# A change to a kernel

A Trainium2 kernel in Tile. Each change is traced through the code before it is run; then its result is given, and at the end why.

## The inputs

From the reference program:

~~~python
D_MODEL = 1024
BATCH = 1
SEQ = 512
DEPTH = 2
HEAD_DIM = 64
N_SB_HEADS = 12
SB_WIDTH = N_SB_HEADS * HEAD_DIM
N_MEM_HEADS = 4
MEM_WIDTH = N_MEM_HEADS * HEAD_DIM
MEM_TOKENS = 256
MIX_WIDTH = SB_WIDTH + MEM_WIDTH
POOL_WINDOWS = (2, 4, 8, 16)
N_POOL_GROUPS = len(POOL_WINDOWS)
POOL_WIDTH = SB_WIDTH
POOL_GROUP = POOL_WIDTH // N_POOL_GROUPS
D_FF = -(-8 * D_MODEL // (3 * 256)) * 256
SB_BLOCK = 128
N_A_LAYERS = DEPTH // 2
N_B_LAYERS = DEPTH - N_A_LAYERS
EPS = 1e-6
kernel_name = "yoco_pool_stickbreak_hybrid"
_drawn_inputs = setup_inputs
def setup_inputs(seed: int = 0) -> dict:
    key = jax.random.key(seed)
    ks = jax.random.split(key, 24)
    f32 = jnp.float32
    out_gain = (2.0 * DEPTH) ** -0.5
    def w(k, shape, fan_in, gain=1.0):
        return jax.random.normal(k, shape, f32) * (gain * fan_in ** -0.5)
    def g(k, shape):
        return 1.0 + 0.05 * jax.random.normal(k, shape, f32)
    na, nb = N_A_LAYERS, N_B_LAYERS
    return {
        "x": jax.random.normal(ks[0], (BATCH, SEQ, D_MODEL), f32),
        "mem": jax.random.normal(ks[1], (BATCH, MEM_TOKENS, D_MODEL), f32),
        "mem_norm": g(ks[2], (D_MODEL,)),
        "a_norm_mix": g(ks[3], (na, D_MODEL)),
        "a_w_in": w(ks[4], (na, D_MODEL, MIX_WIDTH), D_MODEL),
        "a_w_group": w(ks[5], (na, N_POOL_GROUPS, POOL_GROUP, POOL_GROUP), POOL_GROUP),
        "a_scale": g(ks[6], (na, POOL_WIDTH)),
        "a_w_mem_kv": w(ks[7], (na, D_MODEL, 2 * MEM_WIDTH), D_MODEL),
        "a_w_out": w(ks[8], (na, MIX_WIDTH, D_MODEL), MIX_WIDTH, out_gain),
        "a_norm_ffn": g(ks[9], (na, D_MODEL)),
        "a_w_gu": w(ks[10], (na, D_MODEL, 2 * D_FF), D_MODEL),
        "a_w_down": w(ks[11], (na, D_FF, D_MODEL), D_FF, out_gain),
        "kv_norm": g(ks[12], (D_MODEL,)),
        "w_kv": w(ks[13], (D_MODEL, 2 * SB_WIDTH), D_MODEL),
        "b_norm_mix": g(ks[14], (nb, D_MODEL)),
        "b_w_q": w(ks[15], (nb, D_MODEL, MIX_WIDTH), D_MODEL),
        "b_w_mem_kv": w(ks[16], (nb, D_MODEL, 2 * MEM_WIDTH), D_MODEL),
        "b_w_out": w(ks[17], (nb, MIX_WIDTH, D_MODEL), MIX_WIDTH, out_gain),
        "b_norm_ffn": g(ks[18], (nb, D_MODEL)),
        "b_w_gu": w(ks[19], (nb, D_MODEL, 2 * D_FF), D_MODEL),
        "b_w_down": w(ks[20], (nb, D_FF, D_MODEL), D_FF, out_gain),
        "final_norm": g(ks[21], (D_MODEL,)),
    }
def setup_inputs(seed=0):
    import zlib
    import numpy as np
    out = dict(_drawn_inputs(seed))
    spreads = {}
    factors = {'mem_norm': 8.0,
     'a_norm_mix': 3.14,
     'a_scale': 2.838,
     'a_norm_ffn': 2.81,
     'kv_norm': 4.167,
     'b_norm_mix': 8.0,
     'b_norm_ffn': 3.206}
    for name, (base, spread) in spreads.items():
        noise = np.random.default_rng([zlib.crc32(name.encode()), seed]).standard_normal(out[name].shape)
        drawn = base * np.exp(spread * noise) if base else spread * noise
        out[name] = __import__('jax').numpy.asarray(drawn.astype(out[name].dtype))
    for name, factor in factors.items():
        out[name] = (out[name] * factor).astype(out[name].dtype)
    return out
~~~

## The kernel

This version passes the check below.

~~~python
from collections import deque
from contextlib import ExitStack
import numpy as np
import concourse.bass as bass
import concourse.tile as tile
from concourse import mybir
from concourse.masks import make_identity
from concourse._compat import with_exitstack
F32 = mybir.dt.float32
F32R = mybir.dt.float32r
AF = mybir.ActivationFunctionType
ALU = mybir.AluOpType
AX = mybir.AxisListType
PSUM = bass.MemoryType.PSUM
P = 128
S = 512
D = 1024
KD = D // P
M = 256
FF = 2816
NJ = FF // P
PARTS = {
    "a": [((0, 8), [(0, 8)]), ((8, 16), [(8, 16)]), ((16, 22), [(16, 22)])],
    "b": [((0, 8), [(0, 8)]), ((8, 16), [(8, 16)]), ((16, 22), [(16, 18)])],
}
LAST = (18, 22)
EPS = 1e-6
SCALE = 0.125
G_MEM, G_AMIX, G_AFFN, G_KV, G_BMIX, G_BFFN, G_FIN = range(7)
WINDOWS = (2, 4, 8, 16)
IN_GROUPS = [(0, 1, 2, 3), (6, 7, 4, 5)]
OUT_PARTS = {"a": [(0, 1, 2, 3, 4, 5, 6, 7)], "b": [(6, 7, 0, 1, 2), (3, 4, 5)]}
NRAW = 4
SLOTS = {"xs": 16, "hm": 16, "kq": 8, "v": 8, "k2": 12, "hl": 4, "wt": 8, "nb": 3, "at": 4, "ev": 3, "ss": 1, "rb": 3}
TAG_OF = {}
for _tag, _names in {
    "xs": "xh xl",
    "hm": "hh hl mixh mixl memh meml v4_a_mem kb",
    "kq": "y xin qs kda",
    "v": "vs kdb v4_b_mem",
    "k2": "x kh kl ph pl",
    "hl": "hk kf qkf qh ql",
    "wt": "pt be u s pf sg xg",
    "nb": "nb it g1 u1 sq bc o",
    "at": "ath atl sql",
    "ev": "tb om ob memraw",
    "ss": "ssq",
    "rb": "rb ssm",
}.items():
    for _n in _names.split():
        TAG_OF[_n] = _tag
WHOLE = 8
NACC = 4
STAGGER = 2
AHEAD = 2
WARM = 20
M_W, M_T, M_AV, M_EVAC, M_MIX, M_POOL = (1.39, 0.87, 0.42, 0.64, 2.75, 0.44)
T_DMA = 1.9
COST = {
    "act": ("act", 0.12, 8.3e-4),
    "acts": ("act", 0.2, 8.3e-4),
    "exp": ("act", 0.33, 8.3e-4),
    "dve": ("dve", 0.065, 1.04e-3),
    "stt": ("dve", 0.13, 1.04e-3),
    "scan": ("dve", 0.05, 2.1e-3),
    "copy": ("sp", 0.63, 0.0),
}
SPACE = {'mem': 3.69, 'sb': 0.66}
ROOM = {'mem': 5, 'sb': 7}
AT_ROOM = 2
POOL_LEAD = 1.32
MAN_A = True
MAN_B = True
QKV_GROUPS = [[('q', 6), ('q', 7), ('q', 0), ('q', 1)], [('k', 0), ('k', 1), ('v', 0)], [('q', 2), ('q', 3), ('q', 4), ('q', 5)], [('k', 2), ('k', 3), ('v', 1)], [('k', 4), ('k', 5), ('v', 2)]]
def _plan():
    k8 = list(range(KD))
    def ffn(l, g):
        out = []
        for (j0, j1), downs in PARTS[l]:
            for _ in range(j0, j1, 2):
                out.append((f"{l}_gu", k8, [(0, 512, g)]))
            for d0, d1 in downs:
                out += [(f"{l}_down", list(range(d0, d1)), None)] * 2
        if l == "b":
            out.append(("b_last", list(range(*LAST)) * 2, None))
        return out
    def out(l):
        return [(f"{l}_out", list(ks), None) for ks in OUT_PARTS[l] for _ in range(2)]
    plan = []
    for l in "ab":
        plan += [("a_in", k8, [(0, 512, G_AMIX)]), (f"{l}_mem", k8, [(0, 512, G_MEM)])]
    plan += [("a_group", list(range(6)), None)]
    plan += out("a")
    plan += ffn("a", G_AFFN)
    for gi, tiles in enumerate(QKV_GROUPS):
        cuts, c = [], 0
        for t, _ in tiles:
            end, g = c + (M if t == "v" else P), G_BMIX if t == "q" else G_KV
            cuts.append((cuts.pop()[0], end, g) if cuts and cuts[-1][2] == g else (c, end, g))
            c = end
        plan.append((f"b_qkv{gi}", k8, cuts))
    plan += out("b")
    plan += ffn("b", G_BFFN)
    return plan
PLAN = _plan()
class Net:
    def __init__(self, ctx, tc, a, out):
        self.ctx, self.tc, self.nc, self.a, self.out = ctx, tc, tc.nc, a, out
        nc = self.nc
        self.const = ctx.enter_context(tc.tile_pool(name="const", bufs=1))
        self.wp = ctx.enter_context(tc.tile_pool(name="wp", bufs=4))
        self.tp = ctx.enter_context(tc.tile_pool(name="tp", bufs=1))
        self.pp = ctx.enter_context(tc.tile_pool(name="pp", bufs=1, space=PSUM))
        self.turn = 0
        self.now = 0.0
        self.when = {}
        self.free = {"act": 0.0, "dve": 0.0, "sp": 0.0}
        self.sides = ()
        self.banks = [0.0] * (8 - NACC)
        self.accs = deque([0.0] * NACC)
        self.gains = self.const.tile([P, 7 * KD + 6], F32, name="gains")
        nc.scalar.dma_start(self.gains, a["gains"])
        self.ident = self.const.tile([P, P], F32, name="ident")
        make_identity(nc, self.ident)
        self.ones = self.const.tile([P, 1], F32, name="ones")
        nc.gpsimd.memset(self.ones, 1.0)
        self.mhalf = self.const.tile([P, 4], F32, name="mhalf")
        nc.gpsimd.memset(self.mhalf, -0.5)
        warm = self.ps("warm")
        for i in range(WARM):
            nc.tensor.transpose(warm[:, (i % 4) * P:(i % 4 + 1) * P], self.ident, self.ident)
        self.feed, self.ahead = self.bricks(), []
        self.xh = [None] * KD
        self.xl = [None] * KD
    def t(self, name, dtype=F32, cols=S):
        tag = TAG_OF[name]
        return self.tp.tile([P, cols], dtype, tag=tag, name=name, bufs=SLOTS[tag])
    def small(self, name, cols):
        return self.tp.tile([P, 4], F32, tag=name, name=name, bufs=4)[:, :cols]
    def ps(self, name, tag="at"):
        return self.pp.tile([P, S], F32, tag=tag, name=name, bufs=NACC if tag == "acc" else 8 - NACC)
    def any_ps(self, name):
        self.turn = (self.turn + 1) % 8
        return self.ps(name, "acc" if self.turn < NACC else "at")
    def gain(self, g, k):
        return self.gains[:, g * KD + k:g * KD + k + 1]
    def ascale(self, n):
        return self.gains[:, 7 * KD + n:7 * KD + n + 1]
    def bricks(self):
        at, chunk = {}, {}
        for name, ks, gains in PLAN:
            w = self.a[name]
            _, _, cb, cols = w.shape
            for k in ks:
                i = at.get(name, 0)
                at[name] = i + 1
                c, b = divmod(i, cb)
                if b == 0:
                    t = self.wp.tile([P, cb, cols], F32, tag="wraw", name=f"wr_{name}_{c}", bufs=NRAW)
                    if i == 0 and name == "a_in":
                        for j in range(cb):
                            self.nc.sync.dma_start(t[:, j, :], w[c, :, j, :])
                            if j == 0:
                                self.first()
                    else:
                        self.nc.sync.dma_start(t, w[c])
                    chunk[name] = t
                yield name, self.wsplit(chunk[name][:, b, :], k, gains, name == "b_last")
    def next_brick(self, name):
        while len(self.ahead) <= AHEAD:
            nxt = next(self.feed, None)
            if nxt is None:
                break
            self.ahead.append(nxt)
        got, parts = self.ahead.pop(0)
        assert got == name
        return parts
    def wsplit(self, w, k, gains=None, stays=False):
        nc = self.nc
        cols = w.shape[-1]
        self.chain([("act", cols), ("dve", cols)] if gains is None else [("acts", cols), ("stt", cols)])
        if stays:
            wh, wl = self.t("xh", F32R), self.t("xl", F32R)
        else:
            wh = self.wp.tile([P, cols], F32R, tag="wh", name="wh", bufs=4)
            wl = self.wp.tile([P, cols], F32R, tag="wl", name="wl", bufs=4)
        if gains is None:
            nc.scalar.copy(wh, w)
            nc.vector.tensor_tensor(out=wl, in0=w, in1=wh.bitcast(F32), op=ALU.subtract)
        else:
            for c0, c1, g in gains:
                nc.scalar.activation(wh[:, c0:c1], w[:, c0:c1], AF.Copy, scale=self.gain(g, k))
                nc.vector.scalar_tensor_tensor(
                    out=wl[:, c0:c1], in0=w[:, c0:c1], scalar=self.gain(g, k),
                    in1=wh.bitcast(F32)[:, c0:c1], op0=ALU.mult, op1=ALU.subtract)
        return wh, wl
    def split(self, src, name="sp"):
        cols = src.shape[-1]
        h = self.t(name + "h", F32R, cols)
        lo = self.t(name + "l", F32R, cols)
        self.nc.scalar.copy(h, src)
        self.nc.vector.tensor_tensor(out=lo, in0=src, in1=h.bitcast(F32), op=ALU.subtract)
        return h, lo
    def in_order(self):
        return self.tc.manual_schedule(engines={mybir.EngineType.PE})
    def tick(self, cols):
        self.now += cols / 2400
    def at(self, *key):
        return self.when.get(key, np.inf)
    def load(self, engine, n, after=0.0):
        engine, fixed, each = COST[engine]
        self.free[engine] = max(self.free[engine], self.now, after) + fixed + n * each
        return self.free[engine]
    def chain(self, ops, after=0.0):
        for engine, n in ops:
            after = self.load(engine, n, after)
        return after
    def copies(self, after, n, *key):
        for par in range(2):
            for _ in range(n):
                after = self.load("copy", 0, after)
            self.when[(*key, par)] = after + T_DMA + M_EVAC
    def bank(self):
        i = int(np.argmin(self.banks))
        return i if self.banks[i] <= self.now else None
    def mm3(self, ps, wh, wl, xh, xl, first, last):
        mm = self.nc.tensor.matmul
        self.tick(3 * xh.shape[-1])
        mm(ps, wh, xh, start=first, stop=False)
        mm(ps, wh, xl, start=False, stop=False)
        mm(ps, wl, xh, start=False, stop=last)
    def stat_add(self, st, src, eng):
        nc = self.nc
        first = "acc" not in st
        sq = self.t(("ssq" if src.shape[-1] == S else "ssm") if first else "sq", F32, src.shape[-1])
        nc.scalar.activation(sq, src, AF.Square)
        if first:
            st["acc"] = sq
        else:
            eng.tensor_tensor(out=st["acc"], in0=st["acc"], in1=sq, op=ALU.add)
    def stat_rs(self, st, more=()):
        nc = self.nc
        sums = [st["acc"], *more]
        width = sums[0].shape[-1]
        nt = width // P
        ps = self.ps("ps_ss")
        for i, acc in enumerate(sums):
            for t in range(nt):
                nc.tensor.matmul(ps[:, t:t + 1], acc[:, t * P:(t + 1) * P], self.ones, start=i == 0 and t == 0,
                                 stop=i == len(sums) - 1 and t == nt - 1)
        var = self.small("var", nt)
        nc.vector.tensor_scalar(out=var, in0=ps[:, :nt], scalar1=1.0 / D, scalar2=EPS, op0=ALU.mult, op1=ALU.add)
        rs = self.small("rs", nt)
        nc.gpsimd.tensor_tensor(out=rs, in0=var, in1=self.mhalf[:, :nt], op=ALU.pow)
        bc = self.t("bc", F32, width)
        nc.vector.tensor_copy(bc.rearrange("p (t f) -> p t f", t=nt), rs.unsqueeze(2).broadcast_to([P, nt, P]))
        st["bc"] = bc
        return rs
    def stat_rb(self, st, in_psum=False):
        nc = self.nc
        bc = st["bc"]
        width = bc.shape[-1]
        pb = self.ps("ps_bc")
        for t in range(width // P):
            nc.tensor.transpose(pb[:, t * P:(t + 1) * P], bc[:, t * P:(t + 1) * P], self.ident)
        if in_psum:
            return pb[:, :width]
        rb = self.t("rb", F32, width)
        nc.scalar.copy(rb, pb[:, :width])
        return rb
    def scales(self, rs):
        sp, sn = self.small("sp", 4), self.small("sn", 4)
        self.nc.vector.tensor_scalar(out=sp, in0=rs, scalar1=SCALE, scalar2=None, op0=ALU.mult)
        self.nc.vector.tensor_scalar(out=sn, in0=rs, scalar1=-SCALE, scalar2=None, op0=ALU.mult)
        return sp, sn
    def new_x(self, n, src):
        self.xh[n], self.xl[n] = self.split(src, "x")
    def old_x(self, n, src):
        nc = self.nc
        x = self.t("x" if n < 6 else "y")
        nc.vector.tensor_tensor(out=x, in0=src, in1=self.xh[n].bitcast(F32), op=ALU.add)
        nc.vector.tensor_tensor(out=x, in0=x, in1=self.xl[n].bitcast(F32), op=ALU.add)
        return x
    def gemm(self, name, ks, rhs, nb, alone=False, fine=False):
        ps = [self.any_ps("acc") if alone else self.ps("acc", "acc") for _ in range(nb)]
        for i, k in enumerate(ks):
            xh, xl = rhs(k)
            wh, wl = self.next_brick(name)
            for n in range(nb):
                b = slice(n * P, (n + 1) * P)
                self.mm3(ps[n], wh[:, b], wl[:, b], xh, xl, i == 0, i == len(ks) - 1)
                if fine and n < nb - 1:
                    yield ps
            yield ps
    def product(self, name, ks, nb, mul, evac, alone=False):
        ps = [self.any_ps("acc") if alone else self.ps("acc", "acc") for _ in range(nb)]
        w = {}
        for i, n in staggered(len(ks), nb):
            if i not in w:
                w[i] = self.next_brick(name)
            if i == 0 and not alone:
                self.until(self.accs.popleft())
            mul(ps[n], n, *w[i], ks[i], i == 0, i == len(ks) - 1)
            if i == len(ks) - 1:
                done = evac(n, ps[n])
                if not alone:
                    self.accs.append(done)
            yield
    def times(self, rhs):
        def mul(ps, n, wh, wl, k, first, last):
            b = slice(n * P, (n + 1) * P)
            self.mm3(ps, wh[:, b], wl[:, b], *rhs(k), first, last)
        return mul
    def fill(self):
        while any(next(s, False) for s in self.sides):
            pass
    def until(self, time):
        while time > self.now:
            if not any(next(s, False) for s in self.sides):
                self.now += 0.1
    def wait(self, *key):
        while self.at(*key) > self.now:
            if not any(next(s, False) for s in self.sides):
                self.now += 0.1
    def weave(self, main, *sides):
        self.sides = sides
        for _ in main:
            self.fill()
        self.sides = ()
    def rest(self, g):
        for more in g:
            if not more:
                self.now += 0.1
    def xr(self, k):
        return self.xh[k], self.xl[k]
    def ffn(self, name, gidx, x, st, final=False):
        nc = self.nc
        rb = None
        nst = {}
        hs = {}
        for pi, ((j0, j1), downs) in enumerate(PARTS[name]):
            for j in range(j0, j1, 2):
                for k, ps in enumerate(self.gemm(f"{name}_gu", range(KD), self.xr, 4, True)):
                    if rb is None and k == 3:
                        self.stat_rs(st)
                    if rb is None and k == 6:
                        rb = self.stat_rb(st)
                for i in range(2):
                    g1 = self.t("g1")
                    nc.vector.tensor_tensor(out=g1, in0=ps[2 * i], in1=rb, op=ALU.mult)
                    u1 = self.t("u1")
                    nc.vector.tensor_tensor(out=u1, in0=ps[2 * i + 1], in1=rb, op=ALU.mult)
                    sg = self.t("sg")
                    nc.scalar.activation(sg, g1, AF.Sigmoid)
                    nc.vector.tensor_tensor(out=u1, in0=g1, in1=u1, op=ALU.mult)
                    nc.vector.tensor_tensor(out=u1, in0=u1, in1=sg, op=ALU.mult)
                    hs[j + i] = self.split(u1, "h")
            for d0, d1 in downs:
                end = d1 == NJ
                for ng in range(2):
                    for ps in self.gemm(f"{name}_down", range(d0, d1), lambda k: hs[k], 4, True):
                        pass
                    for i in range(4):
                        n = 4 * ng + i
                        nc.vector.tensor_tensor(out=x[n], in0=ps[i], in1=x[n], op=ALU.add)
                        if end:
                            self.new_x(n, x[n])
                            self.stat_add(nst, x[n], nc.vector)
        if final:
            self.finish(hs, x)
        return nst
    def finish(self, hs, x):
        nc = self.nc
        ks = range(*LAST)
        w = [[self.next_brick("b_last") for _ in ks] for _ in range(2)]
        def scaled(tok, st):
            xg = []
            for n in range(KD):
                if n % 2 == 0:
                    xg.append(self.t("xg").rearrange("p (i t) -> p i t", i=2))
                nc.scalar.activation(xg[-1][:, n % 2, :], x[n][:, tok], AF.Copy, scale=self.gain(G_FIN, n))
            rb = self.stat_rb(st, True)
            for n in range(KD):
                o = xg[n // 2]
                nc.vector.tensor_tensor(out=o[:, n % 2, :], in0=o[:, n % 2, :], in1=rb, op=ALU.mult)
                if n % 2:
                    nc.sync.dma_start(self.out[:, n - 1:n + 1, tok], o)
                    yield
        done = iter(())
        for th in range(2):
            tok = slice(th * M, (th + 1) * M)
            st, tail = {}, []
            for n in range(KD):
                ps = self.any_ps("last")[:, :M]
                b = slice((n % 4) * P, (n % 4 + 1) * P)
                for i, k in enumerate(ks):
                    wh, wl = w[n // 4][i]
                    self.mm3(ps, wh[:, b], wl[:, b], hs[k][0][:, tok], hs[k][1][:, tok], i == 0, i == len(ks) - 1)
                xn = x[n][:, tok]
                nc.vector.tensor_tensor(out=xn, in0=ps, in1=xn, op=ALU.add)
                if n < KD - 3:
                    self.stat_add(st, xn, nc.vector)
                else:
                    sq = self.t("sql", F32, M)
                    nc.scalar.activation(sq, xn, AF.Square)
                    tail.append(sq)
                if n > 1:
                    next(done, None)
            self.stat_rs(st, tail)
            drain(done)
            done = scaled(tok, st)
        drain(done)
    def stack_q(self, src):
        hl = self.split(src, "q")
        out = []
        for par in range(2):
            t = self.t("qs", F32R)
            for i in range(2):
                to = 64 * (i ^ par)
                self.nc.sync.dma_start(t.bitcast(F32)[to:to + 64], hl[i].bitcast(F32)[64 * par:64 * par + 64])
            out.append(t)
        return out
    def dup_k(self, kf):
        nc = self.nc
        hk, kl = self.t("hk", F32R), self.t("kl", F32R)
        nc.scalar.copy(hk, kf)
        nc.vector.tensor_tensor(out=kl, in0=kf, in1=hk.bitcast(F32), op=ALU.subtract)
        out = []
        for par in range(2):
            to = self.t("kh", F32R), self.t("kb", F32R)
            for t, src in zip(to, (hk, kl)):
                self.both_halves(t, src, par)
            out.append(to)
        return out
    def dup_mem_k(self, kf, name):
        nc = self.nc
        hl = self.t("hk", F32R)
        nc.scalar.copy(hl[:, :M], kf)
        nc.vector.tensor_tensor(out=hl[:, M:], in0=kf, in1=hl.bitcast(F32)[:, :M], op=ALU.subtract)
        out = []
        for par in range(2):
            t = self.t("kd" + name, F32R)
            self.both_halves(t, hl, par)
            out.append((t[:, :M], t[:, M:]))
        return out
    def both_halves(self, t, src, par):
        for i in range(2):
            self.nc.sync.dma_start(t.bitcast(F32)[64 * i:64 * i + 64], src.bitcast(F32)[64 * par:64 * par + 64])
    def stack_v(self, ps, nh, rs, name, whole=False):
        nc = self.nc
        if whole:
            v = self.t(name, F32, M).rearrange("p (h d) -> p h d", h=nh)
            nc.scalar.activation(v, ps.rearrange("p (h d) -> p h d", h=nh), AF.Copy, scale=rs)
            return v
        v = self.t(name, F32R)
        v = v.rearrange("p (h d) -> p h d", h=nh)
        src = ps.rearrange("p (h d) -> p h d", h=nh)
        nc.scalar.activation(v[:, :, 0:64], src, AF.Copy, scale=rs)
        nc.vector.scalar_tensor_tensor(
            out=v[:, :, 64:128], in0=src, scalar=rs, in1=v.bitcast(F32)[:, :, 0:64], op0=ALU.mult, op1=ALU.subtract)
        return v
    def transpose_block(self, blocks, q0, whole=False):
        nc = self.nc
        tp = self.ps("tp")
        for i, blk in enumerate(blocks):
            nc.tensor.transpose(tp[:, i * P:(i + 1) * P], blk, self.ident)
        tp = tp[:, :len(blocks) * P]
        if whole:
            t = self.t("ath", F32, len(blocks) * P)
            nc.scalar.copy(t, tp)
            return t,
        return self.split(tp, "at")
    def finish_head(self, av, o, r):
        tb = self.t("tb")
        self.nc.scalar.copy(tb[0:64], av[64:128])
        self.nc.vector.tensor_tensor(out=o[r:r + 64], in0=av[0:64], in1=tb[0:64], op=ALU.add)
    def mem_weights(self, qs, kd, pr, sp, sn):
        nc = self.nc
        kh, kl = kd
        pt = self.t("pt")
        z = self.ps("zm")
        for i in range(2):
            t = 2 * pr + i
            self.tick(2 * M)
            nc.tensor.matmul(z[:, i * M:(i + 1) * M], qs[:, t * P:(t + 1) * P], kh, start=True, stop=False)
            nc.tensor.matmul(z[:, i * M:(i + 1) * M], qs[:, t * P:(t + 1) * P], kl, start=False, stop=True)
        mx = self.small("mx", 2)
        nc.vector.tensor_reduce(out=mx, in_=z.rearrange("p (a m) -> p a m", a=2), axis=AX.X, op=ALU.max)
        nc.vector.tensor_tensor(out=mx, in0=mx, in1=sn[:, 2 * pr:2 * pr + 2], op=ALU.mult)
        sm = self.small("sm", 2)
        for i in range(2):
            b = slice(i * M, (i + 1) * M)
            nc.scalar.activation(pt[:, b], z[:, b], AF.Exp, scale=sp[:, 2 * pr + i:2 * pr + i + 1], bias=mx[:, i:i + 1],
                                 accum_out=sm[:, i:i + 1])
        nc.vector.reciprocal(sm, sm)
        for i in range(2):
            b = slice(i * M, (i + 1) * M)
            nc.scalar.activation(pt[:, b], pt[:, b], AF.Copy, scale=sm[:, i:i + 1])
        read = self.chain([("dve", S), ("dve", 2), ("exp", M), ("exp", M)])
        return pt, read + M_T, self.chain([("dve", 2), ("acts", M), ("acts", M)], read) + M_W
    def sb_weights(self, qs, kd, qb, sp, sn):
        nc = self.nc
        kh, kl = kd
        end = (qb + 1) * P
        d0 = qb * P
        z = self.ps("zs")
        q = qs[:, d0:end]
        self.tick(2 * end)
        nc.tensor.matmul(z[:, :end], q, kh[:, :end], start=True, stop=False)
        nc.tensor.matmul(z[:, :end], q, kl[:, :end], start=False, stop=True)
        be, nb = self.t("be"), self.t("nb")
        nc.scalar.activation(nb[:, :end], z[:, :end], AF.Sigmoid, scale=sn[:, qb:qb + 1])
        nc.scalar.activation(be[:, :end], z[:, :end], AF.Sigmoid, scale=sp[:, qb:qb + 1])
        nc.gpsimd.affine_select(out=nb[:, d0:end], in_=nb[:, d0:end], pattern=[[-1, P]], base=0,
                                channel_multiplier=1, compare_op=ALU.is_gt, fill=1.0)
        nc.gpsimd.affine_select(out=be[:, d0:end], in_=be[:, d0:end], pattern=[[-1, P]], base=0,
                                channel_multiplier=1, compare_op=ALU.is_gt, fill=0.0)
        it = self.t("it")
        nc.vector.tensor_tensor_scan(out=it[:, :end][:, ::-1], data0=nb[:, :end][:, ::-1],
                                     data1=nb[:, :end][:, ::-1], initial=1.0, op0=ALU.mult, op1=ALU.bypass)
        nc.vector.tensor_tensor(out=be[:, :end - 1], in0=be[:, :end - 1], in1=it[:, 1:end], op=ALU.mult)
        read = self.chain([("act", end), ("act", end)])
        return be, read + M_T, self.chain([("scan", end), ("dve", end)], read + 0.4) + M_W
    def heads(self, kind, nh, nu, ready, weights, blocks, v, vready, done, whole=lambda h: False):
        wts, ats, due = {}, {}, {}
        n = nh * nu
        w = t = a = 0
        space = 0.0
        while a < n:
            now, bank = self.now, self.bank()
            ha, ia = divmod(a, nu)
            ht, it = divmod(t, nu)
            hw, iw = divmod(w, nu)
            if a < t and due["t", a] <= now and vready(ha) <= now and (ia or bank is not None):
                parts = ats.pop(a)
                if ia == 0:
                    av, home = self.ps("av"), bank
                    self.banks[home] = np.inf
                cols = slice(S - parts[0].shape[-1], S)
                self.tick((4 if whole(ha) else 2) * parts[0].shape[-1])
                vv = v(ha, ia)
                to = av[:, cols]
                for i, part in enumerate(parts):
                    self.nc.tensor.matmul(to, vv, part, start=ia == 0 and i == 0,
                                          stop=ia == nu - 1 and i == len(parts) - 1)
                a += 1
                if ia == nu - 1:
                    self.banks[home] = self.chain([("act", S), ("dve", S)]) + M_AV
                    done(ha, av)
            elif (t < n and t - a < AT_ROOM and w >= (ht + 1) * nu and due["w", ht * nu + nu - 1] <= now
                  and bank is not None):
                blk = blocks(wts, ht, it)
                self.tick(P * 2 * len(blk))
                ats[t] = self.transpose_block(blk, it, whole(ht))
                cols = P * len(blk)
                due["t", t] = self.banks[bank] = self.chain([("act", cols), ("dve", cols)]) + M_T
                t += 1
            elif w < n and w - t < ROOM[kind] and max(ready(hw), space) <= now and bank is not None:
                space = now + SPACE[kind]
                wts[hw, iw], self.banks[bank], due["w", w] = weights(hw, iw)
                w += 1
            else:
                yield False
                continue
            yield True
def staggered(nk, nb):
    for k in range(nk - STAGGER):
        for n in range(nb):
            yield k, n
    for n in range(nb):
        for k in range(nk - STAGGER, nk):
            yield k, n
def drain(g):
    for _ in g:
        pass
@with_exitstack
def trunk_kernel(ctx: ExitStack, tc: tile.TileContext, a, out):
    nc = tc.nc
    net = Net(ctx, tc, a, out)
    def mem_kv(name, mh, ml, rs, rb, res, tag):
        if tag == "acc":
            for _ in range(2):
                net.until(net.accs.popleft())
        pk = net.ps("acck", tag).rearrange("p (n m) -> p n m", n=2)
        pv = net.ps("accv", tag).rearrange("p (n m) -> p n m", n=2)
        for k in range(KD):
            wh, wl = net.next_brick(name)
            for n in range(2):
                b = slice(n * P, (n + 1) * P)
                net.mm3(pk[:, n, :], wh[:, b], wl[:, b], mh[k], ml[k], k == 0 and n == 0, k == KD - 1 and n == 1)
            yield
            for m in range(2):
                b = slice(m * P, (m + 1) * P)
                net.mm3(pv[:, m, :], mh[k][:, b], ml[k][:, b], wh[:, M:], wl[:, M:], k == 0 and m == 0, k == KD - 1 and m == 1)
            yield
        kd = []
        for n in range(2):
            kf = net.t("kf", F32, M)
            nc.vector.tensor_tensor(out=kf, in0=pk[:, n, :], in1=rb(), op=ALU.mult)
            kd += net.dup_mem_k(kf, name[0])
        v = [net.stack_v(pv[:, m, :], 4, rs()[:, m:m + 1], "v4_" + name) for m in range(2)]
        done = net.chain([("dve", M), ("act", M), ("dve", M)] * 2)
        if tag == "acc":
            net.accs += [done] * 2
        done = net.chain([("act", M), ("dve", M)] * 2)
        for n in range(2):
            net.copies(done, 4, name, n)
        net.when[name, "v"] = done + M_EVAC
        res.append((kd, v))
        yield
    def mem_attn(name, qs, kv, mh, ml, scales):
        kd, v = kv
        o = {}
        def done(h, av):
            if h % 2 == 0:
                o[h // 2] = net.t("om")
            net.finish_head(av, o[h // 2], (h % 2) * 64)
            if h % 2:
                mh[6 + h // 2], ml[6 + h // 2] = net.split(o[h // 2], "mix")
                net.when["mix", name[0], 6 + h // 2] = net.chain([("act", S), ("dve", S)]) + M_MIX
        def blocks(w, h, kb):
            return [w[h, t // 2][:, (t % 2) * M + kb * P:(t % 2) * M + (kb + 1) * P] for t in range(4)]
        return net.heads("mem", 4, 2, lambda h: max(net.at(name, h // 2, h % 2), net.at("q", name[0], 6 + h // 2, h % 2)),
                         lambda h, i: net.mem_weights(qs[h], kd[h], i, *scales()),
                         blocks, lambda h, kb: v[kb][:, h, :], lambda h: net.at(name, "v"), done)
    mh, ml = [None] * KD, [None] * KD
    mix = lambda k: (mh[k], ml[k])
    st, x = {}, [None] * KD
    st = {}
    def out_proj(l, side):
        for pi, ks in enumerate(OUT_PARTS[l]):
            last_part = pi == len(OUT_PARTS[l]) - 1
            for ng in range(2):
                def mul(ps, n, wh, wl, k, first, last):
                    net.wait("mix", l, k)
                    net.times(mix)(ps, n, wh, wl, k, first, last)
                def evac(n, ps):
                    m = 4 * ng + n
                    if pi == 0:
                        x[m] = net.old_x(m, ps)
                    else:
                        nc.vector.tensor_tensor(out=x[m], in0=ps, in1=x[m], op=ALU.add)
                    done = net.chain([("dve", S)] * (1 if pi else 2))
                    if last_part:
                        net.new_x(m, x[m])
                        net.stat_add(st, x[m], nc.gpsimd)
                        net.chain([("act", S), ("dve", S), ("act", S)])
                    return done + M_T
                net.weave(net.product(f"{l}_out", ks, 4, mul, evac), side)
        net.rest(side)
    def load_x(k):
        x = xin.pop(k)
        net.new_x(k, x)
        return net.xr(k), x
    inv = net.const.tile([P, 16], F32, name="inv")
    nc.gpsimd.iota(inv, pattern=[[1, 16]], base=1, channel_multiplier=0, allow_small_or_imprecise_dtypes=True)
    nc.vector.reciprocal(inv, inv)
    rb = None
    ph, pl = [None] * 6, [None] * 6
    qs = [None] * 4
    def evac_u(ps):
        u = net.t("u")
        nc.vector.tensor_tensor(out=u, in0=ps, in1=rb, op=ALU.mult)
        return u
    def pool_tile(n, u):
        pf = net.t("pf")
        sm = net.t("s")
        rows = {}
        for half in range(2):
            rows.setdefault((n * P + half * 64) // 192, []).append(half)
        for g, halves in rows.items():
            w = WINDOWS[g]
            r = slice(min(halves) * 64, (max(halves) + 1) * 64)
            nc.vector.tensor_tensor_scan(out=sm[r, :w], data0=u[r, :w], data1=u[r, :w], initial=0.0,
                                         op0=ALU.add, op1=ALU.bypass)
            nc.vector.tensor_tensor_scan(out=sm[r, w:], data0=u[r, w:], data1=u[r, :S - w], initial=sm[r, w - 1:w],
                                         op0=ALU.add, op1=ALU.subtract)
            e = w - 1
            nc.vector.scalar_tensor_tensor(out=pf[r, e:], in0=sm[r, e:], scalar=1.0 / w, in1=u[r, e:],
                                           op0=ALU.mult, op1=ALU.subtract)
            nc.vector.tensor_tensor(out=pf[r, :e], in0=sm[r, :e], in1=inv[r, :e], op=ALU.mult)
            nc.vector.tensor_tensor(out=pf[r, :e], in0=pf[r, :e], in1=u[r, :e], op=ALU.subtract)
        ph[n], pl[n] = net.split(pf, "p")
        net.when["pool", n] = net.chain([("scan", S), ("dve", S)] * len(rows) + [("act", S), ("dve", S)]) + M_POOL
    def mem_q(n, ps):
        qs[2 * n], qs[2 * n + 1] = net.stack_q(ps)
        done = net.chain([("act", S), ("dve", S)])
        net.copies(done, 2, "q", "a", 6 + n)
        return done + M_T
    def group(sg):
        for _ in range(3):
            net.until(net.accs.popleft())
        ps = [net.ps("accg", "acc") for _ in range(3)]
        ins = {0: (0, 1), 1: (0, 1, 2), 2: (1, 2)}
        for i in range(3):
            net.wait("pool", 3 * sg + i)
            wh, wl = net.next_brick("a_group")
            for o in range(3):
                if i in ins[o]:
                    b = slice(o * P, (o + 1) * P)
                    net.mm3(ps[o], wh[:, b], wl[:, b], ph[3 * sg + i], pl[3 * sg + i],
                            i == ins[o][0], i == ins[o][-1])
                if i == ins[o][-1]:
                    n = 3 * sg + o
                    h, lo = net.t("mixh", F32R), net.t("mixl", F32R)
                    nc.scalar.activation(h, ps[o], AF.Copy, scale=net.ascale(n))
                    nc.vector.scalar_tensor_tensor(out=lo, in0=ps[o], scalar=net.ascale(n), in1=h.bitcast(F32),
                                                   op0=ALU.mult, op1=ALU.subtract)
                    mh[n], ml[n] = h, lo
                    done = net.chain([("act", S), ("dve", S)])
                    net.when["mix", "a", n] = done + M_MIX
                    net.accs.append(done + M_T)
                yield
    xs, xin = {}, {}
    def fetch_x(k):
        xin[k] = net.t("xin")
        nc.sync.dma_start(xin[k], a["x"][:, k, :])
    net.first = lambda: fetch_x(0)
    net.ahead.append(next(net.feed))
    def x_at(k):
        if k < 4:
            for i in range(4) if k == 3 else (0,):
                fetch_x(k + 1 + i)
        for i in range(k, KD if k == 4 else k + 1):
            if i not in xs:
                xs[i], xin[i] = load_x(i)
        return xs[k]
    memh, meml = [], []
    mst, kvs = {}, []
    def load_mem(k):
        m2 = net.t("memraw")
        nc.sync.dma_start(m2.rearrange("p (k m) -> p k m", k=2), a["mem"][:, k:k + 2, :])
        h, lo = net.split(m2, "mem")
        for i in range(2):
            b = slice(i * M, (i + 1) * M)
            memh.append(h[:, b])
            meml.append(lo[:, b])
            net.stat_add(mst, m2[:, b], nc.vector)
    def pool_tiles(ns, us):
        for n in ns:
            while n not in us:
                yield False
            while net.free["dve"] > net.now + POOL_LEAD:
                yield False
            pool_tile(n, us[n])
            yield True
    us = {}
    def mul_in(ps, n, wh, wl, k, first, last):
        nonlocal rs, sc, rb
        if n == 0 and k not in seen:
            seen.add(k)
            x_at(k)
        net.times(net.xr)(ps, n, wh, wl, k, first, last)
        if n == 3 and k < KD - STAGGER:
            for i in (k,) if k < 4 else range(4, KD) if k == 4 else ():
                net.stat_add(st, xin.pop(i), nc.vector)
            if k % 2 and k > 1:
                load_mem(k - 3)
            if k == 5:
                rs = net.stat_rs(st)
                sc = net.scales(rs)
        if n == 0 and k == KD - 2:
            rb = net.stat_rb(st)
    def evac_in(n, ps):
        n = IN_GROUPS[box["in"]][n]
        if n < 6:
            us[n] = evac_u(ps)
            return net.load("dve", S) + M_T
        return mem_q(n - 6, ps)
    rs = sc = None
    seen = set()
    box = {"in": 0}
    drain(net.product("a_in", range(KD), 4, mul_in, evac_in, True))
    for k in (4, 6):
        load_mem(k)
    pt = pool_tiles(range(6), us)
    with net.in_order() if MAN_A else ExitStack():
        for k, _ in enumerate(mem_kv("a_mem", memh, meml, lambda: mrs, lambda: mrb, kvs, "at")):
            if k == 5:
                mrs = net.stat_rs(mst)
            if k == 11:
                mrb = net.stat_rb(mst)
            next(pt, None)
        box["in"] = 1
        net.weave(net.product("a_in", range(KD), 4, net.times(net.xr), evac_in), pt)
        ma = mem_attn("a_mem", qs, kvs[0], mh, ml, lambda: sc)
        net.weave(mem_kv("b_mem", memh, meml, lambda: mrs, lambda: mrb, kvs, "acc"), pt, ma)
        net.rest(pt)
        net.weave(group(0), ma)
        net.weave(group(1), ma)
        st = {}
        out_proj("a", ma)
    st = net.ffn("a", G_AFFN, x, st)
    qst, kst = [None] * 16, [None] * 12
    qm = [None] * 4
    vt = {}
    mh, ml = [None] * KD, [None] * KD
    def qkv(gi):
        tiles = QKV_GROUPS[gi]
        units = [u for u, (t, _) in enumerate(tiles) for _ in range(1 + (t == "v"))]
        first = units.index(len(tiles) - 1)
        def evac(n, ps):
            t, i = tiles[units[n]]
            if t == "v":
                vt.setdefault(i, [])
                for m in range(2):
                    tok = 2 * (n - first) + m
                    vt[i].append(net.stack_v(ps[:, m * M:(m + 1) * M], 4, box["rs"][:, tok:tok + 1], "vs", 4 * i >= WHOLE))
            elif t == "k":
                f = net.t("qkf")
                nc.vector.tensor_tensor(out=f, in0=ps, in1=box["rb"], op=ALU.mult)
                kst[2 * i], kst[2 * i + 1] = net.dup_k(f)
            elif i < 6:
                qst[2 * i], qst[2 * i + 1] = net.stack_q(ps)
            else:
                qm[2 * i - 12], qm[2 * i - 11] = net.stack_q(ps)
            ops = [("act", S), ("dve", S)]
            done = net.chain([("dve", S)] + ops if t == "k" else ops)
            if t == "v":
                net.when[t, "b", i] = done + M_EVAC
            else:
                net.copies(done, 4 if t == "k" else 2, t, "b", i)
            return done + M_T
        def mul(ps, n, wh, wl, k, begins, ends):
            if gi == 0 and n == 0 and k == 5:
                box["rs"] = net.stat_rs(st)
                box["sc"] = net.scales(box["rs"])
            if gi == 0 and n == 0 and k == 7:
                box["rb"] = net.stat_rb(st)
            xh, xl = net.xr(k)
            if tiles[units[n]][0] != "v":
                b = slice(n * P, (n + 1) * P)
                net.mm3(ps, wh[:, b], wl[:, b], xh, xl, begins, ends)
                return
            for m in range(2):
                b = slice((2 * (n - first) + m) * P, (2 * (n - first) + m + 1) * P)
                net.mm3(ps[:, m * M:(m + 1) * M], xh[:, b], xl[:, b], wh[:, first * P:], wl[:, first * P:],
                        begins and m == 0, ends and m == 1)
        return net.product(f"b_qkv{gi}", range(KD), len(units), mul, evac, gi == 0)
    def attention():
        o = {}
        def done(h, av):
            if h >= WHOLE:
                if h % 2 == 0:
                    o[h // 2] = net.t("mixh", F32R), net.t("mixl", F32R)
                r = slice(64 * (h % 2), 64 * (h % 2) + 64)
                hi, lo = o[h // 2]
                nc.scalar.copy(hi[r], av[r])
                nc.vector.tensor_tensor(out=lo[r], in0=av[r], in1=hi.bitcast(F32)[r], op=ALU.subtract)
                if h % 2:
                    mh[h // 2], ml[h // 2] = hi, lo
                    net.when["mix", "b", h // 2] = net.chain([("act", S), ("dve", S)]) + M_MIX
                return
            if h % 2 == 0:
                o[h // 2] = net.t("ob")
            net.finish_head(av, o[h // 2], (h % 2) * 64)
            if h % 2:
                mh[h // 2], ml[h // 2] = net.split(o[h // 2], "mix")
                net.when["mix", "b", h // 2] = net.chain([("act", S), ("dve", S)]) + M_MIX
        def blocks(w, h, kb):
            return [w[h, qb][:, kb * P:(kb + 1) * P] for qb in range(kb, 4)]
        return net.heads("sb", 12, 4, lambda h: max(net.at("q", "b", h // 2, h % 2), net.at("k", "b", h // 2, h % 2)),
                         lambda h, i: net.sb_weights(qst[h], kst[h], i, *box["sc"]), blocks,
                         lambda h, kb: vt[h // 4][kb][:, (h % 4) // 2 * 2:(h % 4) // 2 * 2 + 2, :] if h >= WHOLE
                         else vt[h // 4][kb][:, h % 4, :], lambda h: net.at("v", "b", h // 4), done, lambda h: h >= WHOLE)
    att = attention()
    ma = mem_attn("b_mem", qm, kvs[1], mh, ml, lambda: box["sc"])
    with net.in_order() if MAN_B else ExitStack():
        for gi in range(len(QKV_GROUPS)):
            net.weave(qkv(gi), ma, att)
        net.rest(ma)
        st = {}
        out_proj("b", att)
    net.ffn("b", G_BFFN, x, st, final=True)
def _feature_major(x):
    x = np.asarray(x)[0]
    return np.ascontiguousarray(x.T.reshape(-1, P, x.shape[0]).transpose(1, 0, 2))
def _chunks(bricks, cb=2):
    b = np.stack(bricks)
    n, p, c = b.shape
    return np.ascontiguousarray(b.reshape(n // cb, cb, p, c).transpose(0, 2, 1, 3))
def _rows(w, k):
    return w[k * P:(k + 1) * P]
def _by_k(w, cols, ks=None):
    ks = range(w.shape[0] // P) if ks is None else ks
    return [_rows(w, k)[:, cols] for k in ks]
def kernel(**inputs):
    import concourse.bacc as bacc
    from concourse.bass_utils import run_bass_kernel_spmd
    w = {k: np.asarray(v) for k, v in inputs.items()}
    arr = {"x": _feature_major(w["x"]), "mem": _feature_major(w["mem"])}
    gains = [w["mem_norm"], w["a_norm_mix"][0], w["a_norm_ffn"][0], w["kv_norm"], w["b_norm_mix"][0],
             w["b_norm_ffn"][0], w["final_norm"], w["a_scale"][0]]
    arr["gains"] = np.ascontiguousarray(np.concatenate([g.reshape(-1, P).T for g in gains], axis=1))
    halves = [slice(0, 512), slice(512, 1024)]
    cols = [np.concatenate([np.arange(n * P, (n + 1) * P) for n in ns]) for ns in IN_GROUPS]
    arr["a_in"] = _chunks([b for c in cols for b in _by_k(w["a_w_in"][0], c)])
    for l in "ab":
        arr[f"{l}_out"] = _chunks([b for ks in OUT_PARTS[l] for c in halves for b in _by_k(w[f"{l}_w_out"][0], c, ks)])
    for l in "ab":
        arr[f"{l}_mem"] = _chunks(_by_k(w[f"{l}_w_mem_kv"][0], slice(0, 512)))
        gu, dn = w[f"{l}_w_gu"][0], w[f"{l}_w_down"][0]
        bl = []
        for j in range(0, NJ, 2):
            cols = np.concatenate([np.arange(c, c + P) for c in (j * P, FF + j * P, (j + 1) * P, FF + (j + 1) * P)])
            bl += _by_k(gu, cols)
        arr[f"{l}_gu"] = _chunks(bl)
        bl = []
        for _, downs in PARTS[l]:
            for d0, d1 in downs:
                for c in halves:
                    bl += _by_k(dn, c, range(d0, d1))
        arr[f"{l}_down"] = _chunks(bl)
        if l == "b":
            arr["b_last"] = _chunks([b for c in halves for b in _by_k(dn, c, range(*LAST))])
    grp = np.zeros((2, 3 * P, 3 * P), w["a_w_group"].dtype)
    for g in range(4):
        b = slice((g % 2) * 192, (g % 2 + 1) * 192)
        grp[g // 2, b, b] = w["a_w_group"][0, g]
    arr["a_group"] = _chunks([grp[g, i * P:(i + 1) * P] for g in (0, 1) for i in range(3)], 3)
    cut = {"q": lambda n: w["b_w_q"][0][:, n * P:(n + 1) * P], "k": lambda n: w["w_kv"][:, n * P:(n + 1) * P],
           "v": lambda n: w["w_kv"][:, 768 + n * M:768 + (n + 1) * M]}
    for gi, tiles in enumerate(QKV_GROUPS):
        arr[f"b_qkv{gi}"] = _chunks(_by_k(np.concatenate([cut[t](n) for t, n in tiles], axis=1), slice(None)))
    nc = bacc.Bacc("TRN2", target_bir_lowering=False, num_devices=1)
    aps = {}
    feed = {}
    for k, v in arr.items():
        feed[f"in_{k}_dram"] = v
        aps[k] = nc.dram_tensor(f"in_{k}_dram", v.shape, mybir.dt.from_np(v.dtype), kind="ExternalInput").ap()
    out = nc.dram_tensor("out_0_dram", (P, KD, S), F32, kind="ExternalOutput").ap()
    with tile.TileContext(nc, schedule_with_timeline_sim=True) as tc:
        trunk_kernel(tc, aps, out)
    r = run_bass_kernel_spmd(nc, [feed], core_ids=[0])
    y = r.results[0]["out_0_dram"]
    return np.ascontiguousarray(y.transpose(1, 0, 2).reshape(D, S).T)[None]
~~~

## The check

Each version is built for the chip and then run in the instruction-level simulator with its race detector on. The run must end, and the outputs must be finite and agree with the reference within bounds. A version can fail by a data race, a semaphore race, a deadlock, NaN or inf, wrong values, a read of memory that it has not written, or a refusal by the build. The simulator fills memory that was never written with NaN and refuses most reads of bytes that still belong to an earlier tile. Tile gives a tile its slot at its first write; tiles of one tag take their slots in the order in which the code first writes them, while other ready work may be reordered; a deadlock over slots is found when the kernel is built. The race detector takes semaphore waits and drains, with what follows from them, as order. Queue order serves between TensorE's matmuls and transposes, except in the row-tile case below; on another engine it does not order a compute instruction's write after an earlier compute instruction's read, whatever the distance. It also counts as data races, when nothing orders them, two engines on one PSUM bank and 32-partition quadrant, reads included; two matmuls from different row tiles of one tiling mode into one bank and quadrant; and two Pool instructions in which different Q7 cores both read or both write the same 16 partitions, the cores being counted from each operand's start partition. A wait on an engine's compute instruction covers its earlier compute instructions. Most reads of SBUF or PSUM bytes last written under another tensor's name are refused, padding included.

## Change 1, to the kernel above

~~~diff
--- before.py
+++ after.py
@@ -31,21 +31,22 @@
 IN_GROUPS = [(0, 1, 2, 3), (6, 7, 4, 5)]
 OUT_PARTS = {"a": [(0, 1, 2, 3, 4, 5, 6, 7)], "b": [(6, 7, 0, 1, 2), (3, 4, 5)]}
 NRAW = 4
-SLOTS = {"xs": 16, "hm": 16, "kq": 8, "v": 8, "k2": 12, "hl": 4, "wt": 8, "nb": 3, "at": 4, "ev": 3, "ss": 1, "rb": 3}
+SLOTS = {"xs": 16, "hm": 8, "kq": 8, "v": 8, "k2": 6, "hl": 2, "wt": 8, "nb": 3, "at": 4, "ev": 3, "ss": 1, "rb": 3}
+PAIRS = "hm", "k2", "hl"
 TAG_OF = {}
 for _tag, _names in {
     "xs": "xh xl",
-    "hm": "hh hl mixh mixl memh meml v4_a_mem kb",
+    "hm": "hp mixp memp kd1",
     "kq": "y xin qs kda",
-    "v": "vs kdb v4_b_mem",
-    "k2": "x kh kl ph pl",
-    "hl": "hk kf qkf qh ql",
+    "v": "vs kdb v4_a_mem",
+    "k2": "xp kd0 pp",
+    "hl": "kp qp",
     "wt": "pt be u s pf sg xg",
     "nb": "nb it g1 u1 sq bc o",
     "at": "ath atl sql",
     "ev": "tb om ob memraw",
-    "ss": "ssq",
-    "rb": "rb ssm",
+    "ss": "ssq kf qkf",
+    "rb": "rb ssm v4_b_mem",
 }.items():
     for _n in _names.split():
         TAG_OF[_n] = _tag
@@ -135,6 +136,11 @@
     def t(self, name, dtype=F32, cols=S):
         tag = TAG_OF[name]
         return self.tp.tile([P, cols], dtype, tag=tag, name=name, bufs=SLOTS[tag])
+    def pair(self, name, dtype=F32R, cols=S):
+        tag = TAG_OF[name]
+        assert tag in PAIRS
+        t = self.tp.tile([P, 2 * cols], dtype, tag=tag, name=name, bufs=SLOTS[tag])
+        return t.rearrange("p (i n) -> p i n", i=2)
     def small(self, name, cols):
         return self.tp.tile([P, 4], F32, tag=name, name=name, bufs=4)[:, :cols]
     def ps(self, name, tag="at"):
@@ -196,8 +202,13 @@
         return wh, wl
     def split(self, src, name="sp"):
         cols = src.shape[-1]
-        h = self.t(name + "h", F32R, cols)
-        lo = self.t(name + "l", F32R, cols)
+        if name + "p" in TAG_OF:
+            t = self.pair(name + "p", F32R, cols)
+            self.last_pair = t
+            h, lo = t[:, 0], t[:, 1]
+        else:
+            h = self.t(name + "h", F32R, cols)
+            lo = self.t(name + "l", F32R, cols)
         self.nc.scalar.copy(h, src)
         self.nc.vector.tensor_tensor(out=lo, in0=src, in1=h.bitcast(F32), op=ALU.subtract)
         return h, lo
@@ -277,7 +288,9 @@
         self.xh[n], self.xl[n] = self.split(src, "x")
     def old_x(self, n, src):
         nc = self.nc
-        x = self.t("x" if n < 6 else "y")
+        if n < 6 and n % 2 == 0:
+            self.xpair = self.pair("xp", F32)
+        x = self.xpair[:, n % 2] if n < 6 else self.t("y")
         nc.vector.tensor_tensor(out=x, in0=src, in1=self.xh[n].bitcast(F32), op=ALU.add)
         nc.vector.tensor_tensor(out=x, in0=x, in1=self.xl[n].bitcast(F32), op=ALU.add)
         return x
@@ -415,37 +428,30 @@
         out = []
         for par in range(2):
             t = self.t("qs", F32R)
-            for i in range(2):
-                to = 64 * (i ^ par)
-                self.nc.sync.dma_start(t.bitcast(F32)[to:to + 64], hl[i].bitcast(F32)[64 * par:64 * par + 64])
+            self.halves(t, [part[64 * par:64 * par + 64] for part in hl])
             out.append(t)
         return out
     def dup_k(self, kf):
-        nc = self.nc
-        hk, kl = self.t("hk", F32R), self.t("kl", F32R)
-        nc.scalar.copy(hk, kf)
-        nc.vector.tensor_tensor(out=kl, in0=kf, in1=hk.bitcast(F32), op=ALU.subtract)
+        hk, kl = self.split(kf, "k")
+        hl = self.last_pair
         out = []
         for par in range(2):
-            to = self.t("kh", F32R), self.t("kb", F32R)
-            for t, src in zip(to, (hk, kl)):
-                self.both_halves(t, src, par)
-            out.append(to)
+            t = self.pair(f"kd{par}")
+            self.halves(t, [hl[64 * par:64 * par + 64]] * 2)
+            out.append((t[:, 0], t[:, 1]))
         return out
     def dup_mem_k(self, kf, name):
-        nc = self.nc
-        hl = self.t("hk", F32R)
-        nc.scalar.copy(hl[:, :M], kf)
-        nc.vector.tensor_tensor(out=hl[:, M:], in0=kf, in1=hl.bitcast(F32)[:, :M], op=ALU.subtract)
+        self.split(kf, "k")
+        hl = self.last_pair
         out = []
         for par in range(2):
-            t = self.t("kd" + name, F32R)
-            self.both_halves(t, hl, par)
-            out.append((t[:, :M], t[:, M:]))
+            t = self.t("kd" + name, F32R).rearrange("p (i n) -> p i n", i=2)
+            self.halves(t, [hl[64 * par:64 * par + 64]] * 2)
+            out.append((t[:, 0], t[:, 1]))
         return out
-    def both_halves(self, t, src, par):
-        for i in range(2):
-            self.nc.sync.dma_start(t.bitcast(F32)[64 * i:64 * i + 64], src.bitcast(F32)[64 * par:64 * par + 64])
+    def halves(self, t, srcs):
+        for i, src in enumerate(srcs):
+            self.nc.sync.dma_start(t.bitcast(F32)[64 * i:64 * i + 64], src.bitcast(F32))
     def stack_v(self, ps, nh, rs, name, whole=False):
         nc = self.nc
         if whole:
@@ -604,7 +610,7 @@
             net.accs += [done] * 2
         done = net.chain([("act", M), ("dve", M)] * 2)
         for n in range(2):
-            net.copies(done, 4, name, n)
+            net.copies(done, 2, name, n)
         net.when[name, "v"] = done + M_EVAC
         res.append((kd, v))
         yield
@@ -702,7 +708,8 @@
                             i == ins[o][0], i == ins[o][-1])
                 if i == ins[o][-1]:
                     n = 3 * sg + o
-                    h, lo = net.t("mixh", F32R), net.t("mixl", F32R)
+                    mp = net.pair("mixp")
+                    h, lo = mp[:, 0], mp[:, 1]
                     nc.scalar.activation(h, ps[o], AF.Copy, scale=net.ascale(n))
                     nc.vector.scalar_tensor_tensor(out=lo, in0=ps[o], scalar=net.ascale(n), in1=h.bitcast(F32),
                                                    op0=ALU.mult, op1=ALU.subtract)
@@ -819,7 +826,7 @@
             if t == "v":
                 net.when[t, "b", i] = done + M_EVAC
             else:
-                net.copies(done, 4 if t == "k" else 2, t, "b", i)
+                net.copies(done, 2, t, "b", i)
             return done + M_T
         def mul(ps, n, wh, wl, k, begins, ends):
             if gi == 0 and n == 0 and k == 5:
@@ -842,7 +849,8 @@
         def done(h, av):
             if h >= WHOLE:
                 if h % 2 == 0:
-                    o[h // 2] = net.t("mixh", F32R), net.t("mixl", F32R)
+                    mp = net.pair("mixp")
+                    o[h // 2] = mp[:, 0], mp[:, 1]
                 r = slice(64 * (h % 2), 64 * (h % 2) + 64)
                 hi, lo = o[h // 2]
                 nc.scalar.copy(hi[r], av[r])
~~~

### Trace

1. The diff in order.
   - `SLOTS`: `hm` 16→8, `k2` 12→6, `hl` 4→2, and these three become pair tags.
   - `TAG_OF`: `hm` holds `hp mixp memp kd1`, `k2` holds `xp kd0 pp`, `hl` holds `kp qp`. `v4_a_mem` moves to `v`, `v4_b_mem` to `rb`, and `kf`, `qkf` to `ss`. `xs` still lists `xh xl`.
   - `pair`: allocates `[P, 2*cols]`, viewed as `p i n`.
   - `split`: takes a pair when `name + "p" in TAG_OF`, else two singles. It sets `last_pair`.
   - `old_x`: tiles 0 to 5 come from three `xp` pairs in F32.
   - `stack_q`, `dup_k`, `dup_mem_k`, `halves`: fewer DMAs, each over both halves of a pair. `qs` loses its `i ^ par` swap.
   - `copies` counts go 4→2. They feed only the Python time model.
   - `group` and `done`: `mixp` pairs replace `mixh`, `mixl`.

2. Space. Pairs of 2×512 fp32 are 4 KiB, against 2 KiB singles. `hm` is 8×4 = 32 KiB (was 16×2), `k2` 6×4 = 24 KiB (was 12×2), `hl` 2×4 = 8 KiB (was 4×2). The other counts are unchanged, so there is no growth.

3. Does dropping `i ^ par` change values? For `par` = 1, `qs` now holds the high part in rows 0–63 and the low part in rows 64–127. The stationary operand `qs` meets `kh`, whose two 64-row halves are copies of the same key rows. The contraction gives (high + low)·`kh` in either order, and likewise for `kl`. The values stand.

4. Are the merged copies well shaped?
   - In `dup_k`, `hl[64 * par:64 * par + 64]` is [64, 2, 512] and `t.bitcast(F32)[64 * i:64 * i + 64]` is [64, 2, 512].
   - In `dup_mem_k`, the source pair has `cols` = 256, so both sides are [64, 2, 256].
   - In `stack_q`, each side is [64, 512].
   - Partitions come from dim 0 and the later steps stay in the row, as the Trainium skill's SBUF page requires. Every row of each destination is written by the two trips of `halves`.

5. Does `ss` with its single slot jam?
   - First `ssq`: written in `a_in`, last read by `stat_rs(st)` at `k == 5`.
   - The four `kf` tiles of the two `mem_kv` calls follow, each read only by its `split`.
   - Then comes `ssq` of `out_proj("a")`, read by `stat_rs` at `k == 3` of the first FFN gemm, then `ssq` of the FFN end, read at `gi == 0`, `k == 5`.
   - `QKV_GROUPS[0]` holds only q tiles, so every `qkf` comes later, and `ssq` of `out_proj("b")` later still. Lifetimes do not overlap, so the slot serves.

6. Does `rb` with three slots jam?
   - In first-write order the tiles are `ssm`, `rb` of `a_in`, `mrb`, then two `v4_b_mem`.
   - `ssm` ends at `stat_rs(mst)`. `rb` of `a_in` ends with the `evac_u` of tiles 4 and 5, before `mem_kv("b_mem")`. Both `v4_b_mem` get slots.
   - The FFN's `rb` follows `mrb`, whose last readers are the `kf` products. The `qkv` `rb` follows the FFN's. At the end `v4_b_mem` is dead, leaving room for the FFN `rb` and two `ssm`. This closes.

7. Which splits now take a pair? The callers pass "h", "mix", "mem", "p", "q", "k", "at" and "x". "hp", "mixp", "memp", "pp", "qp" and "kp" are present, and "atp" is absent, so "at" stays on singles. "x" gives "xp". Is "xp" in `TAG_OF`? Yes: `"k2": "xp kd0 pp"`, where it is listed for `old_x`. So `new_x`, which calls `self.split(src, "x")`, no longer reaches `self.t("xh")` and `self.t("xl")`; it calls `pair("xp", F32R, 512)`. The assertion `tag in PAIRS` holds for `k2`, so tracing goes on. The `xs` tag is then used only by `wsplit` with `stays`.

8. How many `xp` pairs are alive in `a_in`?
   - `mul_in` calls `x_at(k)` at n = 0. k = 0, 1, 2, 3 each make one pair through `load_x` → `new_x`. At k = 4, `range(k, KD)` makes pairs 4, 5, 6 and 7.
   - That is eight `xp` tiles in tag `k2` before any other name of that tag, against `SLOTS["k2"]` = 6. Pairs 0 to 5 fill the slots, and pair 6 needs one released.

9. When does pair 0 end?
   - `net.xr(0)` is read by the first `a_in` group and again by the second, `net.weave(net.product("a_in", range(KD), 4, net.times(net.xr), evac_in), pt)`. It is read last by `old_x` in `out_proj("a")`, through `self.xh[n].bitcast(F32)` and then `self.xl[n].bitcast(F32)`.
   - Pairs 1 to 5 have the same readers.
   - None can be released before the second `a_in` group and `old_x` have run.

10. Can those readers run without pair 6?
    - `staggered(8, 4)` gives k = 0 to 5 across all n, then for each n k = 6 and 7. The first group's bank n = 0 needs `mm3` with `xh[6]` before it closes.
    - The second group also reads `xh[6]` for each of its outputs, and each of `old_x`'s inputs comes from an `a_out` product over `mix`, which needs mixed outputs from that same `a_in`.
    - So pair 6's first write waits for a release of a pair 0 to 5, that release waits for `old_x`, and `old_x` waits on results that need pair 6. The cycle has no other way out.

11. Can another order break it? Tiles of one tag take slots in the order of their first writes in the code, and the six already placed are all `xp` from `new_x`. Nothing shorter-lived sits in `k2`: the `pp` and `kd0` tiles come later. Reordering other ready work frees no `k2` slot.

12. The remaining hunk places, briefly.
    - `mixp` and `memp` in `hm`: four `memp` pairs and eight `mixp` pairs share 8 slots. `memp` ends after the b-side `mem_kv`, which precedes `group(0)`, so the first four `mixp` fit beside four `memp`, and the rest follow.
    - `pp` needs six pairs in `k2` on top of the live `xp`, a second shortage in the same tag.
    - `kp` and `qp` tiles end with their copies.

13. Weighing. Shapes, the row order of `qs`, `ss` and `rb` close. The name collision of `xp` routes eight long-lived activation pairs into six slots, and the seventh can never be placed on any schedule. This is met while the slots are being assigned, before any simulated data could be wrong. The forecast is a slot deadlock found at build.

Verdict before the run: it deadlocks (chance of passing: 3 in 100).

### Result

The version deadlocked.

~~~text
DeadlockException: Deadlock detected!
Tile xp_246 (needed by I-247, InstTensorCopy from kernel.py::212) is waiting for a slot of tag 'k2' of pool 'tp' (bufs=6); all of that tag's slots are held by xp_127, xp_150, xp_176, xp_206, xp_240, xp_243.
Tile acc_597 (needed by I-609, InstMatmult from kernel.py::240) is waiting for a slot of tag 'acc' (without tag= or offset=, a tile's tag is its name) of pool 'pp' (bufs=4); all of that tag's slots are held by acc_111, acc_112, acc_113, acc_596.
Tile wh_602 (needed by I-604, InstActivation from kernel.py::198) is waiting for a slot of tag 'wh' (without tag= or offset=, a tile's tag is its name) of pool 'wp' (bufs=4); all of that tag's slots are held by wh_236, wh_276, wh_536, wh_552.
Tile wr_b_mem_1_795 (needed by I-796, InstDMACopy from kernel.py::172) is waiting for a slot of tag 'wraw' of pool 'wp' (bufs=4); all of that tag's slots are held by wr_a_in_5_600, wr_a_in_6_634, wr_a_in_7_678, wr_b_mem_0_722.
If the tiles on a line above must be live at the same time, raise bufs= for their tag or give some of them another tag.
  line 940, in kernel: with tile.TileContext(nc, schedule_with_timeline_sim=True) as tc:
~~~

## Trying a fix

Steps 7 to 10 found this: xp_246, wanted in tag k2 (bufs=6), is the seventh pair that new_x's split takes, xp_127 to xp_243 holding all six. A repair must return new_x to xs; renaming old_x's pair does so and keeps every merge.

~~~diff
--- before.py
+++ after.py
@@ -40,5 +40,5 @@
     "kq": "y xin qs kda",
     "v": "vs kdb v4_a_mem",
-    "k2": "xp kd0 pp",
+    "k2": "xo kd0 pp",
     "hl": "kp qp",
     "wt": "pt be u s pf sg xg",
@@ -290,5 +290,5 @@
         nc = self.nc
         if n < 6 and n % 2 == 0:
-            self.xpair = self.pair("xp", F32)
+            self.xpair = self.pair("xo", F32)
         x = self.xpair[:, n % 2] if n < 6 else self.t("y")
         nc.vector.tensor_tensor(out=x, in0=src, in1=self.xh[n].bitcast(F32), op=ALU.add)
~~~

With xp out of TAG_OF, split(src, "x") takes xh and xl from sixteen xs slots. In k2 six pp end before three xo, which end before six kd0; the last three xo follow heads 0 to 5, which release three kd0. Space is unchanged. The risk is hm, where kd1 and mixp total nine pairs at head 8 against eight slots; head 9's score matmuls or the first output part must release one. Neither waits for the new pair, so passing is likely. Chance of passing: 86 in 100.

The patched version passed the check.

The pass confirms that renaming `old_x`'s pair frees `split(src, "x")` for `xs`, and that the `hm` shortage the forecast weighed does not stop the build; it proves no other hunk alone, and the patched version was not run on a chip. The patch cures the fault for the check, adds no order and gives up no merge. Another place to mend is `split`, with an explicit argument instead of the name test. That a repair must return `new_x` to `xs`, as the try says, is too strict: the message also names more slots for the tag, where space allows, or some other tag.

## Why change 1 failed

The check states the deciding rule: a tile takes its slot at its first write, and tiles of one tag are first written in code order. A tile whose slot can come free only through work that needs that tile can therefore never be placed. Before the change `split` had no pair branch, so the long-lived activation halves always went to `xs`, whose sixteen slots hold all of them.

On a chip. The build stops while the instructions are being ordered, so no program exists and nothing reaches a chip.

The trace in hindsight. Step 7 decided it, by asking which `split` names now match a pair; steps 8 to 10 closed the count and the cycle, and they hold.

One line of step 1 is partly false, though nothing later rests on it: only `dup_k` issues fewer DMAs (eight to four a call). `stack_q` and `dup_mem_k` issue four a call before and after, and each copy in `stack_q` covers one half of a pair, not both.

Step 12's second shortage, six `pp` pairs on top of live `xp`, follows from the same collision. The patched version does not have it, since its only early tenants of `k2` are the six `pp`. Its pass also agrees with what steps 3 to 6 say of the `qs` order, the merged copies, `ss` and `rb`, which the deadlock alone leaves open.

To carry over. When a helper picks its allocation by testing whether a built name is in a table, list every caller's built name against every entry of the table. Then count the tiles that must be live at once in the tag that each caller now lands in.
